# A change to a kernel

A Trainium2 kernel in Tile. Each change is traced through the code before it is run; then its result is given, and at the end why.

## The inputs

From the reference program:

~~~python
D_MODEL = 2048
BATCH = 1
SEQ = 256
DEPTH = 1
HEAD_DIM = 128
SB_HEADS = 6
SB_BLOCK = 128
DIL_GROUPS = ((128, 1), (512, 4), (2048, 16))
DIL_HEADS_PER_GROUP = 2
DIL_HEADS = DIL_HEADS_PER_GROUP * len(DIL_GROUPS)
GLA_HEADS = 4
GLA_DK = 128
GLA_DV = 256
GLA_GATE_RANK = 16
GLA_GATE_TAU = 16.0
GLA_CHUNK = 64
N_BRANCH = 3
D_FF = -(-8 * D_MODEL // (3 * 256)) * 256
N_MOD = 6
EPS = 1e-6
SB_W = SB_HEADS * HEAD_DIM
DIL_W = DIL_HEADS * HEAD_DIM
DIL_OUT_W = DIL_HEADS_PER_GROUP * HEAD_DIM
GLA_QK_W = GLA_HEADS * GLA_DK
GLA_V_W = GLA_HEADS * GLA_DV
IN_SPLITS = (SB_W, SB_W, SB_W, DIL_W, DIL_W, DIL_W, GLA_QK_W, GLA_QK_W, GLA_V_W, GLA_V_W, GLA_GATE_RANK, N_BRANCH * D_MODEL)
IN_WIDTH = sum(IN_SPLITS)
kernel_name = "hybrid_sb_dilated_gla_adaln_block"
_drawn_inputs = setup_inputs
def setup_inputs(seed: int = 0) -> dict:
    key = jax.random.key(seed)
    ks = jax.random.split(key, 20)
    L, D = DEPTH, D_MODEL
    def normal(k, shape, scale):
        return jax.random.normal(k, shape, jnp.float32) * scale
    return {
        "x": normal(ks[0], (BATCH, SEQ, D), 1.0),
        "c": normal(ks[1], (BATCH, D), 1.0),
        "w_ada": normal(ks[2], (L, D, N_MOD * D), 0.5 * D ** -0.5),
        "b_ada": normal(ks[3], (L, N_MOD * D), 0.02),
        "norm1_gain": 1.0 + normal(ks[4], (L, D), 0.02),
        "norm2_gain": 1.0 + normal(ks[5], (L, D), 0.02),
        "w_in": normal(ks[6], (L, D, IN_WIDTH), D ** -0.5),
        "sb_q_gain": 1.0 + normal(ks[7], (L, HEAD_DIM), 0.02),
        "sb_k_gain": 1.0 + normal(ks[8], (L, HEAD_DIM), 0.02),
        "dil_q_gain": 1.0 + normal(ks[9], (L, HEAD_DIM), 0.02),
        "dil_k_gain": 1.0 + normal(ks[10], (L, HEAD_DIM), 0.02),
        "w_gla_a": normal(ks[11], (L, GLA_GATE_RANK, GLA_QK_W), GLA_GATE_RANK ** -0.5),
        "b_gla_a": normal(ks[12], (L, GLA_QK_W), 0.02),
        "gla_out_gain": 1.0 + normal(ks[13], (L, GLA_DV), 0.02),
        "w_br_sb": normal(ks[14], (L, SB_W, D), SB_W ** -0.5),
        "w_br_dil": normal(ks[15], (L, DIL_OUT_W, D), DIL_OUT_W ** -0.5),
        "w_br_gla": normal(ks[16], (L, GLA_V_W, D), GLA_V_W ** -0.5),
        "w_out": normal(ks[17], (L, D, D), D ** -0.5),
        "w_ffn_in": normal(ks[18], (L, D, 2 * D_FF), D ** -0.5),
        "w_ffn_out": normal(ks[19], (L, D_FF, D), D_FF ** -0.5),
    }
def setup_inputs(seed=0):
    import zlib
    import numpy as np
    out = dict(_drawn_inputs(seed))
    spreads = {}
    factors = {'norm1_gain': 8.0,
     'norm2_gain': 8.0,
     'sb_q_gain': 28.673,
     'sb_k_gain': 30.827,
     'dil_q_gain': 8.0,
     'dil_k_gain': 8.0,
     'w_gla_a': 2.965,
     'b_gla_a': 41.957,
     'gla_out_gain': 8.0}
    for name, (base, spread) in spreads.items():
        noise = np.random.default_rng([zlib.crc32(name.encode()), seed]).standard_normal(out[name].shape)
        drawn = base * np.exp(spread * noise) if base else spread * noise
        out[name] = __import__('jax').numpy.asarray(drawn.astype(out[name].dtype))
    for name, factor in factors.items():
        out[name] = (out[name] * factor).astype(out[name].dtype)
    return out
~~~

## The kernel

This version passes the check below. Parts that the changes do not touch are left out, as marked.

~~~python
from contextlib import ExitStack, contextmanager, nullcontext
import numpy as np
import concourse.bass as bass
import concourse.tile as tile
from concourse import mybir
from concourse.masks import make_identity
from concourse._compat import with_exitstack
F32 = mybir.dt.float32
F32R = mybir.dt.float32r
U8 = mybir.dt.uint8
AF = mybir.ActivationFunctionType
ALU = mybir.AluOpType
AX = mybir.AxisListType
P = 128
T = 256
NT = T // P
D = 2048
KC = D // P
DFF = 5632
NB = 512
# ... lines 21 to 27 left out
SEG_SHIFT1, SEG_SCALE1, SEG_GATE1, SEG_SHIFT2, SEG_SCALE2, SEG_GATE2 = range(6)
# ... lines 29 to 32 left out
AHEAD = 4000
WARM = (8, 2, 2, 2, 1, 2, 2, 4)
BADA = 58
RATE_FIRST = 0.8
BLOCKS_X, BLOCKS_Y, BLOCKS_Z = (1, 2, 3, 4), (5, 6, 7, 8), (9, 10, 11, 12, 0)
TWO = 3
VISITS = ((BLOCKS_X, 1, 4, 4, 5), (BLOCKS_Z, 1, 5, 5, 7), (BLOCKS_Y, 3, 7, 7, 9), (BLOCKS_X, 4, 9, 9, 11),
# ... lines 40 to 53 left out
RANK = 16
ROW_N1, ROW_N2, ROW_SBQ, ROW_SBK, ROW_DILQ, ROW_DILK, ROW_GB, ROW_GG = 16, 32, 48, 49, 50, 51, 52, 56
def shape_constants():
    i = np.arange(P)
    low = (i[:, None] > i[None, :]).astype(np.float32)
# ... lines 59 to 68 left out
    for lv in GLA_LEVELS:
        seg = (i[:, None] // (2 * lv)) == (i[None, :] // (2 * lv))
# ... lines 71 to 75 left out
def trunk(ctx: ExitStack, tc: tile.TileContext, I, out):
    nc = tc.nc
    const = ctx.enter_context(tc.tile_pool(name="const", bufs=1))
    slot = ctx.enter_context(tc.tile_pool(name="slot", bufs=1))
    wp = ctx.enter_context(tc.tile_pool(name="wp", bufs=4))
    sp = ctx.enter_context(tc.tile_pool(name="sp", bufs=3))
    away = ctx.enter_context(tc.tile_pool(name="away", bufs=1, space=bass.MemoryType.DRAM))
# ... lines 83 to 85 left out
    def nm(base):
        uid[0] += 1
        return f"{base}_{uid[0]}"
    def S(tag, shape, dtype=F32):
        return slot.tile(shape, dtype, tag=tag, name=nm(tag))
    def small(shape, dtype=F32, bufs=8):
        return sp.tile(shape, dtype, tag="tiny", name=nm("tiny"), bufs=bufs)
    def scr(shape, dtype=F32):
        return sp.tile(shape, dtype, tag="scr", name=nm("scr"))
    def acc_bank(shape=None):
        return psa.tile(shape or [P, NB], F32, tag="acc", name=nm("acc"))
    def misc_bank(shape):
        return psm.tile(shape, F32, tag="misc", name=nm("misc"))
    @contextmanager
    def prio(offset=AHEAD):
        with tc.high_priority(offset=offset):
            start = tc.cur_priority
            yield
            n = tc.cur_priority - start
        tc.cur_priority += n
    state = {"rate": 0.0}
    bg = []
    after = []
# ... lines 109 to 121 left out
        return S(more[i], [P, 2, NB]) if i < len(more) else wp.tile([P, 2, NB], F32, tag="raw", name=nm("raw"))
    def load_weights(src, k0, k1, b, spare=(), ahead=True, late=None):
        parts = []
        step, w = 2, NB
        with prio() if ahead else nullcontext():
            for ka in range(k0, k1, step):
                n = min(step, k1 - ka)
                raw = raw_tile(state.get("load_raws", ()))
                state["load"] = nc.sync.dma_start(raw[:, :n, :], src[b, :, ka : ka + n, :])
                i = len(spare) - (k1 - ka)
                if i >= 0:
                    hi = S(spare[i], [P, step, w], F32R)
                    lo = S(spare[i + 1], [P, step, w], F32R)
                else:
                    hi = wp.tile([P, step, w], F32R, tag="whi", name=nm("whi"), bufs=4)
                    lo = wp.tile([P, step, w], F32R, tag="wlo", name=nm("wlo"), bufs=4)
                if i >= 0 and late is not None:
                    state["casts_after"] = late
                with tc.issue_after(state["casts_after"]) if "casts_after" in state else nullcontext():
                    state["cast"] = nc.scalar.copy(hi[:, :n, :], raw[:, :n, :])
                state["split"] = nc.vector.tensor_tensor(lo[:, :n, :], raw[:, :n, :], hi[:, :n, :].bitcast(F32), op=ALU.subtract)
                parts += [(hi[:, i, :], lo[:, i, :]) for i in range(n)]
        if late is not None:
            state.pop("casts_after", None)
        return parts
    def mm3(ps, lh, ll, rh, rl, start, stop, seeded=False):
        nc.tensor.matmul(ps, lh, rh, start=start, stop=False, skip_group_check=seeded)
        nc.tensor.matmul(ps, lh, rl, start=False, stop=False, skip_group_check=seeded)
        state["mm"] = nc.tensor.matmul(ps, ll, rh, start=False, stop=stop, skip_group_check=seeded)
    def block(pss, act, src, k0, k1, b, base=0, w=None, tiles=range(NT), go_on=False, more=False, seeded=False,
              steps=None, pace=None):
        if w is None:
            w = load_weights(src, k0, k1, b)
        if pace is None:
            pace = 1.0 if tiles[-1] == NT - 1 else 0.0
        for k in range(k0, k1):
            if (k - k0) % 2 == 0:
                tick(state["rate"] * pace)
            if k - k0 == DEFER and later:
                with tc.issue_after(state["mm"].ins), prio():
                    later.pop()()
            if steps and k - k0 in steps:
                with tc.issue_after(state["mm"].ins), prio():
                    steps[k - k0]()
            wh, wl = w[k - k0]
            for t in tiles:
                h, l = act(base + k, t)
                mm3(pss[t], h, l, wh, wl, k == k0 and not go_on, k == k1 - 1 and not more, seeded)
# ... lines 170 to 179 left out
        return (S(tag, [P, 2, NB], F32R) for tag in tags)
    def load_pair(src, p, b0, b1, fast, tags):
        def raw_at(b):
            raw = raw_tile(state.get("more_raws", ()))
            nc.sync.dma_start(raw, src[b, :, 2 * p : 2 * p + 2, :])
            return raw
# ... lines 186 to 192 left out
        def split(src):
# ... lines 194 to 198 left out
            else:
                hi = wp.tile([P, 2, NB], F32R, tag="whi", name=nm("whi"), bufs=4)
                lo = wp.tile([P, 2, NB], F32R, tag="wlo", name=nm("wlo"), bufs=4)
            nc.scalar.copy(hi[:, :n, :], src)
            state["split"] = sub(lo[:, :n, :], src, hi[:, :n, :].bitcast(F32))
            return [(hi[:, i, :], lo[:, i, :]) for i in range(n)]
        with prio():
            if not fast:
                return [split(raw_at(b0)), split(raw_at(b1))]
            r0, r1 = raw_at(b0), raw_at(b1)
            b11, b21 = split(r0)
# ... lines 210 to 212 left out
            (b22,) = split(r1[:, 1:2])
            sub(tb[:, 0], r1[:, 1], ta[:, 0])
            sub(tb[:, 1], r0[:, 1], tb[:, 0])
            t1, t3 = split(ta)
            t2, t4 = split(tb)
            return b11, b21, b22, t1, t3, t2, t4
    def fast_products(src, b0, b1, order, at, sums, own, other, tags, hooks={}, more=False, look=None):
        ws, splits = [], []
        def load(n):
            while len(ws) < min(n, len(order)):
                ws.append(load_pair(src, order[len(ws)][0], b0, b1, order[len(ws)][1], tags))
                splits.append(state["split"])
        soon = AHEAD if hooks or more else 2 * AHEAD
        load(look or (LOOK if hooks else len(order)))
        o = [[own([P, NB]) for _ in range(NT)] for _ in range(2)]
        shared = []
        end = len(order)
        first_fast, last_fast = (f(n for n, (_, fast) in enumerate(order) if fast) for f in (min, max))
        last_plain = max(n for n in range(last_fast) if not order[n][1])
        add = lambda dst, x: nc.vector.tensor_tensor(dst, dst, x, op=ALU.add)
        def merge(half):
            with prio(soon):
                add(o[0][half], (first, third)[half])
                add(o[1][half], u[:, 1 - half])
        for n, (p, fast) in enumerate(order):
            if look:
                state["split"] = splits[min(n + 1, end - 1)]
# ... lines 240 to 244 left out
            if n == 1 and later:
                with tc.issue_after(state["mm"].ins), prio():
                    later.pop()()
            for half in range(2):
                if n == last_fast + 2 + half:
                    merge(half)
            merged = n > last_fast
            if fast:
                if not shared:
                    shared = [other([P, NB]) for _ in range(4)]
# ... lines 255 to 258 left out
                for dst, (h, l), (wh, wl) in zip((p1, o[0][0], o[1][0], p5, p7, p6, o[0][1]), lefts, w):
                    mm3(dst, h, l, wh, wl, n == first_fast and any(dst is x for x in shared), n == last_fast)
            else:
                for c in range(2):
                    for t in range(NT):
                        for k in range(2):
                            h, l = at(2 * p + k, t)
                            closed = n == end - 1 and not more or merged or (c, t) == (1, 1) and n == last_plain
                            mm3(o[c][t], h, l, *w[c][k], n == 0 and k == 0, k == 1 and closed, merged)
            if n == last_fast:
                with prio(soon):
                    u, first, third = S("KC", [P, 2, NB]), S("T6", [P, NB]), scr([P, NB])
                    nc.scalar.copy(first, p1)
                    nc.vector.tensor_tensor(u[:, 0], p6, first, op=ALU.add)
                    nc.vector.tensor_tensor(u[:, 1], p5, u[:, 0], op=ALU.add)
                    nc.vector.tensor_tensor(third, p7, u[:, 0], op=ALU.add)
                    nc.vector.tensor_tensor(u[:, 0], p5, third, op=ALU.add)
        for half in range(2):
            if end <= last_fast + 2 + half:
                merge(half)
        return o
    def split_from_psum(hi, lo, ps):
        nc.scalar.copy(hi, ps)
        nc.vector.tensor_tensor(lo, ps, hi.bitcast(F32), op=ALU.subtract)
    ident = const.tile([P, P], F32, name="ident")
    make_identity(nc, ident)
    made = next(i for i in reversed(nc.cur_bb.bb.instructions) if i.engine == mybir.EngineType.Pool)
    eps_c = const.tile([P, 3], F32, name="eps_c")
    nc.vector.memset(eps_c[:, 2:3], 1.0)
    ones_r = const.tile([P, P], F32R, name="ones_r")
    nc.vector.tensor_copy(ones_r, eps_c[:, 2:3].to_broadcast([P, P]))
    ones = ones_r.bitcast(F32)
    nc.vector.memset(eps_c[:, 0:1], EPS)
    nc.vector.memset(eps_c[:, 1:2], 1.5)
    nc.scalar.preload_act_table_set("natural_log_exp_and_others")
    vec = const.tile([P, BADA + 6 * KC], F32, name="vec")
    pick = const.tile([P, KC], F32R, name="pick")
    nc.vector.tensor_tensor(pick, ident[:, :KC], ident[:, KC : 2 * KC], op=ALU.add)
    def spread(v, quarters, tag, first=False):
# ... lines 298 to 302 left out
        for _ in range(4 if tag == "T6" else 1):
            yield
        def behind():
            return nullcontext() if first else tc.issue_after(state["mm"].ins)
        ps = misc_bank([P, P])
        with behind():
            nc.tensor.transpose(ps, hl.bitcast(F32), ident)
        (nc.vector.tensor_copy if first else nc.scalar.copy)(vT, ps)
        yield
        for q, dst in enumerate(quarters):
            ps = misc_bank([P, NB])
            for j in range(4):
                k = 4 * q + j
                with behind():
                    state["spread"] = nc.tensor.matmul(
                        ps[:, j * P : (j + 1) * P], pick[:, k : k + 1].to_broadcast([P, P]), vT, start=True, stop=True
                    )
            if not first:
                nc.scalar.copy(dst, ps)
                yield
            else:
                state.setdefault("spreads", []).append((dst, ps))
    def rsqrt_parts(ss, inv_n, shape):
        v = small(shape)
        nc.vector.tensor_scalar(v, ss, inv_n, EPS, op0=ALU.mult, op1=ALU.add)
        y = small(shape)
        nc.scalar.activation(y, v, AF.Ln)
        nc.scalar.activation(y, y, AF.Exp, scale=-0.5)
        z = small(shape)
        nc.vector.scalar_tensor_tensor(z, y, y, v, op0=ALU.mult, op1=ALU.mult)
        nc.vector.tensor_scalar(z, z, -0.5, 1.5, op0=ALU.mult, op1=ALU.add)
        return y, z
    def rsqrt(ss, inv_n, shape):
        v = small(shape)
        nc.vector.tensor_scalar(v, ss, inv_n, EPS, op0=ALU.mult, op1=ALU.add)
        y = small(shape)
        nc.scalar.activation(y, v, AF.Ln)
        nc.scalar.activation(y, y, AF.Exp, scale=-0.5)
        z = small(shape)
        nc.vector.tensor_mul(z, y, y)
        nc.vector.tensor_mul(z, z, v)
        nc.vector.tensor_scalar(z, z, -0.5, 1.5, op0=ALU.mult, op1=ALU.add)
# ... lines 345 to 347 left out
    HALF = D // 2
    def columns_of(name):
        return const.tile([P, 2, KC], F32, name=name)
    def load_column(raw, seg, j, half):
        o = (seg * KC + j) * P
        return nc.sync.dma_start(raw, I["ada_t"][o : o + P, half * HALF : (half + 1) * HALF])
    def column_mac(v, seg, j, half, raw):
        o = BADA + seg * KC + j
        part = v[:, 0, j : j + 1]
        return nc.vector.tensor_tensor_reduce(
            out=raw, in0=raw, in1=cB[:, half * HALF : (half + 1) * HALF], scale=1.0,
            scalar=part if half else vec[:, o : o + 1], op0=ALU.mult, op1=ALU.add,
            accum_out=v[:, 1, j : j + 1] if half else part,
        )
    def scaled_gain(v, row, j0, j1):
        dst = v[:, 1, j0:j1]
        nc.vector.scalar_tensor_tensor(dst, dst, 1.0, vec[:, row + j0 : row + j1], op0=ALU.add, op1=ALU.mult)
    ADA_TAGS = ("T4", "T5", "OS0", "OS1", "OS2", "OD")
    FIRST_TAGS = ("OS0", "OS1", "OS2", "OD", "T4", "T5", "A5", "A6")
    queue = {}
    @contextmanager
    def in_order(engines=("PE", "Activation", "DVE")):
        traced = nc.cur_bb.bb.instructions
        n = len(traced)
        yield
        for i in traced[n:]:
            if i.engine.name in engines:
                if i.engine in queue:
                    tc.add_manual_dep(
                        i, queue[i.engine].name,
                        mybir.DependencyInfo(mybir.DependencyClass.NoSync, mybir.DependencyReason.DATA), reason="in_order",
                    )
                queue[i.engine] = i
    mod1 = {SEG_SHIFT1: columns_of("shift1"), SEG_SCALE1: columns_of("scale1")}
    def gains(k):
        return (mod1[seg][:, 1, k : k + 1] for seg in (SEG_SHIFT1, SEG_SCALE1))
    def chunk_macs(k, raws):
        for seg, raw in zip((SEG_SCALE1, SEG_SHIFT1), (raws[:2], raws[2:])):
            for half in range(2):
                column_mac(mod1[seg], seg, k, half, raw[half])
            if seg == SEG_SCALE1:
                scaled_gain(mod1[seg], ROW_N1, k, k + 1)
    def ada_chunks(k0, k1):
        count = 0
        for k in range(k0, k1):
            if k % 4 == 0:
                with tc.issue_after(state["split"].ins if "split" in state else queue[mybir.EngineType.DVE]):
                    normed(state["root"], k, k + 4)
            for seg in (SEG_SCALE1, SEG_SHIFT1):
                for half in range(2):
                    with prio():
                        raw = S(ADA_TAGS[count % len(ADA_TAGS)], [P, HALF])
                        load_column(raw, seg, k, half)
                        with tc.issue_after(queue[mybir.EngineType.DVE]):
                            column_mac(mod1[seg], seg, k, half, raw)
                    count += 1
                    if half and seg == SEG_SCALE1:
                        scaled_gain(mod1[seg], ROW_N1, k, k + 1)
# ... lines 406 to 430 stand in the diff
        while macs:
            mac()
            yield
    xT = [S(f"T{j}", [P, 4, T]) for j in range(4)]
    def silu_of_c():
        c = vec[:, :KC]
        turned = small([P, KC])
        nc.scalar.activation(turned, c, AF.Exp, scale=-1.0)
        nc.vector.tensor_scalar(turned, turned, 1.0, None, op0=ALU.add)
        nc.vector.reciprocal(turned, turned)
        nc.vector.tensor_mul(turned, turned, c)
        return turned
    def squares(j, tag, sums):
        sq = S(tag, [P, 4, T])
        if j < 3:
            nc.scalar.activation(sq, xT[j], AF.Square)
        else:
            nc.scalar.activation(sq[:, :2], xT[j][:, :2], AF.Square)
            nc.vector.tensor_tensor(sq[:, 2:], xT[j][:, 2:], xT[j][:, 2:], op=ALU.mult)
        nc.vector.tensor_tensor(sq[:, :2], sq[:, :2], sq[:, 2:], op=ALU.add)
        for n in range(2):
            nc.tensor.matmul(sums, ones, sq[:, n, :], start=(j, n) == (0, 0), stop=(j, n) == (3, 1))
    def root_of(sums):
        act = nc.scalar.activation
        v, y, z, r = (x for x in S("X0", [P, 4, T]).rearrange("p a t -> a p t"))
        first = xT[0][:, 0, :]
        act(y, sums, AF.Ln, bias=eps_c[:, 0:1], scale=1.0 / D)
        nc.vector.tensor_scalar(v, sums, 1.0 / D, EPS, op0=ALU.mult, op1=ALU.add)
        act(y, y, AF.Exp, scale=-0.5)
        act(z, y, AF.Square)
        nc.vector.tensor_tensor(first, first, y, op=ALU.mult)
        nc.vector.tensor_mul(z, z, v)
        nc.vector.tensor_scalar(z, z, -0.5, 1.5, op0=ALU.mult, op1=ALU.add)
        nc.vector.tensor_tensor(first, first, z, op=ALU.mult)
        nc.vector.tensor_mul(r, y, z)
        return r
    def normed(r, k0, k1):
        x = xT[k0 // 4][:, k0 % 4 : (k1 - 1) % 4 + 1]
        nc.vector.tensor_tensor(x, x, r.unsqueeze(1).to_broadcast([P, k1 - k0, T]), op=ALU.mult)
    def keep_warm(n):
        ps = acc_bank()
        for _ in range(n):
            nc.tensor.matmul(ps, ones_r, wide, start=True, stop=True)
    wide = S("H2", [P, NB], F32R)
    nc.vector.tensor_copy(wide, ones[:, 0:1].to_broadcast([P, NB]))
    hT = ([S(f"H{j}", [P, 4, T], F32R) for j in range(4)], [S(f"H{4 + j}", [P, 4, T], F32R) for j in range(4)])
    def make_h(k, early=False):
        sh, sc = gains(k)
        src = xT[k // 4][:, k % 4, :]
        hf = scr([P, T])
        hi = hT[0][k // 4][:, k % 4, :]
        nc.scalar.activation(hi, src, AF.Identity, bias=sh, scale=sc)
        if early:
            nc.vector.tensor_scalar(hf, src, sc, sh, op0=ALU.mult, op1=ALU.add)
        else:
            nc.scalar.activation(hf, src, AF.Identity, bias=sh, scale=sc)
        nc.vector.tensor_tensor(hT[1][k // 4][:, k % 4, :], hf, hi.bitcast(F32), op=ALU.subtract)
    def h_at(k, t):
        c = slice(t * P, (t + 1) * P)
        return hT[0][k // 4][:, k % 4, c], hT[1][k // 4][:, k % 4, c]
    w_in = I["w_in"]
    A = [None] * 13
    carried = []
    def proj_block(k0, k1, b, w=None, carry=False, steps=None, bank=acc_bank):
        go_on = bool(carried)
        pss = carried.pop() if go_on else [bank([P, NB]) for _ in range(NT)]
        seeded = A[b] is not None and not go_on
        if seeded:
            with prio():
                for t in range(NT):
                    nc.scalar.copy(pss[t], A[b][:, t, :])
        block(pss, h_at, w_in, k0, k1, b, w=w, go_on=go_on or seeded, more=carry, seeded=seeded or go_on, steps=steps)
        if carry:
            carried.append(pss)
            return
        evict(b, pss)
    def evict(b, pss):
        with prio():
            if A[b] is None:
# ... lines 510 to 530 stand in the diff
            lo = wp.tile([P, 2, NB], F32R, tag="wlo", name=nm("wlo"), bufs=4)
            nc.scalar.copy(hi[:, 0], raws[k, b][:, 0])
            parts[k, b] = hi[:, 0, :], lo[:, 0, :]
            parts[k, b, "lows"] = [
                lambda: nc.vector.tensor_tensor(lo[:, 0], raws[k, b][:, 0], hi[:, 0].bitcast(F32), op=ALU.subtract)
            ]
        def cast_two(k, b, single=False):
            hi = wp.tile([P, 2, NB], F32R, tag="whi", name=nm("whi"), bufs=4)
            lo = wp.tile([P, 2, NB], F32R, tag="wlo", name=nm("wlo"), bufs=4)
            for n in (0, 1) if single else (slice(0, 2),):
                nc.scalar.copy(hi[:, n], raws[k, b][:, n])
            for n in range(2):
                parts[k, b + n] = hi[:, n, :], lo[:, n, :]
            parts[k, b, "lows"] = [
                lambda n=n: nc.vector.tensor_tensor(lo[:, n], raws[k, b][:, n], hi[:, n].bitcast(F32), op=ALU.subtract)
                for n in ((0, 1) if single else (slice(0, 2),))
            ]
        def lows(k, b):
            parts[k, b, "lows"].pop(0)()
        def products(k, b, pss, start, stop):
            wh, wl = parts[k, b]
# ... lines 552 to 578 stand in the diff
            next(turned)
            keep_warm(WARM[1])
# ... lines 581 to 597 stand in the diff
                    if k == 2:
                        nc.vector.tensor_scalar(part, row, c, None, op0=ALU.mult)
                    else:
                        nc.vector.scalar_tensor_tensor(part, row, c, part, op0=ALU.mult, op1=ALU.add)
            squares(0, "X1", sums)
            keep_warm(WARM[2])
            squares(1, "X2", sums)
            keep_warm(WARM[3])
# ... lines 606 to 632 stand in the diff
            def start_block(b, k=0):
                if b not in banks:
                    banks[b] = [misc_bank([P, NB]) if b in (3, 4, 11, 12, 6, 7) else acc_bank() for _ in range(NT)]
                products(k, b, banks[b], k == 0, b not in BLOCKS_Y or k == TWO - 1)
            def columns(*which):
                for i in which:
                    seg, half = (SEG_SCALE1, SEG_SHIFT1)[i // 2], i % 2
                    column_mac(mod1[seg], seg, 1, half, rows[4 + i])
# ... lines 641 to 695 stand in the diff
                    make_h(2, True)
                    lows(2, 5)
                    cast_two(2, 7)
# ... lines 699 to 706 stand in the diff
    rs = P**-0.5
    nc.vector.tensor_scalar(qg_sb[:, 0:1], vec[:, ROW_SBQ : ROW_SBQ + 1], rs, None, op0=ALU.mult)
    nc.vector.tensor_scalar(qg_sb[:, 1:2], vec[:, ROW_DILQ : ROW_DILQ + 1], rs, None, op0=ALU.mult)
    chunks, steps = ada_chunks(TWO, KC), 0
    visits = [(b, k0, k1, m0 + (m1 - m0) * (n + 1) / len(bs)) for bs, k0, k1, m0, m1 in VISITS for n, b in enumerate(bs)]
    while steps < 4:
        next(chunks)
# ... lines 714 to 720 stand in the diff
    for _ in chunks:
        pass
# ... lines 723 to 729 stand in the diff
    nc.sync.dma_start(near, I["k_dist"][:, 0:2, :])
    nc.sync.dma_start(far, I["k_dist"][:, 2, :])
    dist = [near[:, 0, :], near[:, 1, :], far]
    lvl = kc[:, 2:4, :].bitcast(U8).rearrange("p a (b c) -> p (a b) c", c=P)
    lvl_f = S("T4", [P, len(GLA_LEVELS) + 1, P])
    nc.sync.dma_start(lvl_f, I["k_lvl"])
    nc.gpsimd.tensor_copy(lvl, lvl_f)
    wga = kc[: 2 * RANK, 4:8, :].rearrange("p a b -> p (a b)")
    for i in range(2):
        nc.sync.dma_start(wga[i * RANK : (i + 1) * RANK, :], I["w_gla_a"])
    def head(c, t):
        return A[c // 4][:, t, (c % 4) * P : (c % 4 + 1) * P]
    def head2(c):
        return A[c // 4][:, :, (c % 4) * P : (c % 4 + 1) * P]
    def heads(b):
        return A[b].rearrange("p t (h d) -> p t h d", d=P)
    def qk_norm(parts):
        n = sum(h1 - h0 for _, h0, h1, _ in parts)
        ss = small([P, NT, n])
        places, o = [], 0
        for b, h0, h1, _ in parts:
            for t in range(NT):
                for h in range(h0, h1):
                    junk = scr([P, P])
                    i = o + h - h0
                    nc.scalar.activation(junk, heads(b)[:, t, h, :], AF.Square, accum_out=ss[:, t, i : i + 1])
            places.append(slice(o, o + h1 - h0))
            o += h1 - h0
        r = rsqrt(ss.rearrange("p t h -> p (t h)"), 1.0 / P, [P, NT * n])
        r = r.rearrange("p (t h) -> p t h", t=NT)
        for (b, h0, h1, _), c in zip(parts, places):
            for t in range(NT):
                v = heads(b)[:, t, h0:h1, :]
                nc.vector.tensor_tensor(
                    v, v, r[:, t, c].unsqueeze(2).to_broadcast([P, h1 - h0, P]), op=ALU.mult
                )
    def qk_turn(parts, behind=None):
        for b, h0, h1, gain in parts:
            for h in range(h0, h1, 2):
                ps = misc_bank([P, NT, 2, P])
                for t in range(NT):
                    for i in range(2):
                        with tc.issue_after(behind) if behind is not None else nullcontext():
                            nc.tensor.transpose(ps[:, t, i, :], heads(b)[:, t, h + i, :], ident)
                nc.scalar.activation(heads(b)[:, :, h : h + 2, :], ps, AF.Copy, scale=gain(h))
    W3 = 3 * P
    osb = None
    sb_q = lambda h: qg_sb[:, 0:1]
    sb_k = lambda h: vec[:, ROW_SBK : ROW_SBK + 1]
    sb_parts = ((0, 0, 4, sb_q), (1, 0, 4, lambda h: sb_q(h) if h < 2 else sb_k(h)), (2, 0, 4, sb_k))
    def stick_breaking():
        os_ = [S(f"OS{j}", [P, 2, 2, T], F32R) for j in range(3)]
        hi = [o[:, 0] for o in os_]
        lo = [o[:, 1] for o in os_]
        both = bias.unsqueeze(1).to_broadcast([P, 2, P])
        live = {}
        def scores(h):
            cq, ck = h, N_SB + h
            z = misc_bank([P, W3])
# ... lines 789 to 791 left out
            nc.vector.tensor_tensor(d, d, both, op=ALU.add)
# ... lines 793 to 795 left out
            nc.scalar.activation(soft, soft, AF.Exp, scale=-1.0)
            nc.scalar.activation(soft, soft, AF.Ln, bias=1.0)
            nc.vector.scalar_tensor_tensor(neg, z, 0.0, soft, op0=ALU.max, op1=ALU.add)
            parts = S(f"T{4 + h % 2}", [P, 2, W3], F32R)
            nc.scalar.copy(parts[:, 0, :], neg)
# ... lines 801 to 803 left out
        def sums(h):
            lb, w, parts = live[h]
            cum = misc_bank([P, W3])
# ... lines 807 to 811 left out
        def output(h):
            w, cv = live[h][1], 2 * N_SB + h
            o = misc_bank([P, T])
# ... lines 815 to 822 left out
    def gla():
        hl = S("T6", [P, KC, 2, RANK], F32R)
        raw = wp.tile([P, KC, RANK], F32, tag="raw", name=nm("raw"))
        with prio():
            nc.sync.dma_start(raw, I["w_a"])
            hi, lo = hl[:, :, 0, :], hl[:, :, 1, :]
            nc.scalar.copy(hi, raw)
            nc.vector.tensor_tensor(lo, raw, hi.bitcast(F32), op=ALU.subtract)
        ps = misc_bank([P, T])
# ... lines 832 to 839 left out
        aT = scr([2 * RANK, T])
        nc.scalar.copy(aT, ps[: 2 * RANK, :])
        for i, b in enumerate((9, 10, 11, 12)):
            steps = {1: lambda: sb_step(2 * i), 3: lambda: sb_step(2 * i + 1)}
            if i == 0:
                steps[2] = lambda: qk_turn(sb_parts[2:], state["mm"].ins)
            proj_block(*LAST[b], b, steps=steps)
        with tc.issue_after(state["mm"].ins), prio():
# ... lines 848 to 851 left out
        for h2 in range(2):
            ps = misc_bank([P, 2, T])
# ... lines 854 to 856 left out
            for i in range(2):
                h = 2 * h2 + i
                nc.scalar.activation(pv[:, h, :], ps[:, i, :], AF.Identity, bias=vec[:, ROW_GB + h : ROW_GB + h + 1])
        nc.scalar.activation(suf, pre, AF.Abs)
        nc.scalar.activation(suf, suf, AF.Exp, scale=-1.0)
# ... lines 862 to 865 left out
        for b, sc in ((9, rs), (10, 1.0)):
            banks = []
            for h2 in range(2):
                ps = misc_bank([P, 2, NT, P])
                for i in range(2):
                    for t in range(NT):
                        nc.tensor.transpose(ps[:, i, t, :], head(4 * b + 2 * h2 + i, t), ident)
                banks.append(ps)
            v = A[b].rearrange("p a (b t) -> p (a b) t", t=T)
            for h2 in range(2):
                nc.scalar.activation(
                    v[:, 2 * h2 : 2 * h2 + 2, :], banks[h2].rearrange("p h t d -> p h (t d)"), AF.Copy, scale=sc
                )
            qk.append(A[b].rearrange("p a b -> p (a b)"))
# ... lines 880 to 885 left out
        def scatter_diagonal():
            for t in range(NT):
                ps = misc_bank([P, N_GLA, P])
                for h in range(N_GLA):
                    nc.tensor.matmul(ps[:, h, :], at(kT, h, t), at(qT, h, t), start=True, stop=True)
                nc.vector.copy_predicated(
                    sc_same[:, t * N_GLA : (t + 1) * N_GLA, :],
                    lvl[:, len(GLA_LEVELS), :].unsqueeze(1).to_broadcast([P, N_GLA, P]), ps
                )
        def scatter(level, f, L):
            n, ns = P - L, P // (2 * L)
            odd = lambda x: x.rearrange("p (s two l) -> p s two l", two=2, l=L)[:, :, 1, :]
            ps = misc_bank([P, NT * N_GLA, P // 2])
# ... lines 899 to 906 left out
            nc.vector.copy_predicated(
                dst, mask.unsqueeze(1).to_broadcast([n, NT * N_GLA, ns, L]),
# ... lines 909 to 911 left out
        for li, L in enumerate(GLA_LEVELS + (P,)):
# ... lines 913 to 915 left out
            nc.scalar.activation(fv[:, :, 0, :], sw[:, :, 0, :], AF.Exp, scale=1.0 / 16.0)
            nc.scalar.activation(fv[:, :, 1, :], pw[:, :, 1, :], AF.Exp, scale=1.0 / 16.0)
            nc.vector.tensor_mul(fv[:, :, 0, :], fv[:, :, 0, :], kw[:, :, 0, :])
            nc.vector.tensor_mul(fv[:, :, 1, :], fv[:, :, 1, :], qw[:, :, 1, :])
            if L < P:
                scatter(li, f, L)
                ns = N_GLA * T // (2 * L)
                nc.vector.tensor_tensor(
                    sw[:, :, 0, :], sw[:, :, 0, :], pw[:, :, 1, L - 1 : L].to_broadcast([P, ns, L]), op=ALU.add
                )
                nc.vector.tensor_tensor(
                    pw[:, :, 1, :], pw[:, :, 1, :], pw[:, :, 0, L - 1 : L].to_broadcast([P, ns, L]), op=ALU.add
                )
            else:
                ps = misc_bank([P, N_GLA, P])
                for h in range(N_GLA):
                    nc.tensor.matmul(ps[:, h, :], at(f, h, 0), at(f, h, 1), start=True, stop=True)
                nc.scalar.copy(sc_cross, ps)
        def vh(h, t):
            return A[11 + h // 2][:, t, (h % 2) * T : (h % 2 + 1) * T]
# ... lines 936 to 1004 left out
                state["rows"] = nc.vector.tensor_scalar(p[:, a:b], p[:, a:b], coef[:, t, h : h + 1], None, op0=ALU.mult)
# ... lines 1006 to 1032 left out
    def columns(seg, v):
        if seg == SEG_SCALE2:
            scaled_gain(v, ROW_N2, 0, KC)
        mod2[seg] = v[:, 1, :]
        yield
    def rows_of(name, v, tags):
        rows = [S(tag, [P, 2 * NB]) for tag in tags]
        quarters = [a[:, c : c + NB] for a in rows for c in (0, NB)]
        yield from spread(v[:, 1, :], quarters, {"gate1": "T6", "gate2": "X0"}[name])
        state[name] = quarters
    def background():
        for seg in (SEG_SHIFT2, SEG_SCALE2, SEG_GATE1, SEG_GATE2):
# ... lines 1045 to 1076 left out
    for j in range(2):
        pss = [acc_bank() for _ in range(NT)]
# ... lines 1079 to 1086 left out
    def gate_block(n, br, steps=None):
        pss = [acc_bank() for _ in range(NT)]
# ... lines 1089 to 1097 left out
    def gate_pair(br, order, own, other, rooms, raws=()):
# ... lines 1099 to 1181 left out
    def transpose_split(src, hi, lo, t, bank=misc_bank):
# ... lines 1183 to 1187 left out
    def y_block(n, banks=(acc_bank, misc_bank, acc_bank)):
# ... lines 1189 to 1191 left out
        ):
            pss = [banks[br]([P, NB]) for _ in range(NT)]
# ... lines 1194 to 1245 left out
        nc.scalar.activation(junk, xr, AF.Square, accum_out=x2ss[:, t, n : n + 1])
# ... lines 1247 to 1256 left out
    def norm2_turn(t, xs):
        c = slice(t * P, (t + 1) * P)
        banks = []
# ... lines 1260 to 1264 left out
        for j, ps in enumerate(banks):
            hf = S(("OD", "T6")[j - 2], [P, 4, P]) if t == 0 and j >= 2 else scr([P, 4, P])
            h2_raw[j, t] = hf
            for i in range(4):
                k = 4 * j + i
                sh, sc = sh2[:, k : k + 1], sc2[:, k : k + 1]
# ... lines 1271 to 1281 left out
    def put_away(n):
        x2_away.append(away.tile([P, NT, NB], F32, tag=f"x2_{n}", name=nm("x2")))
# ... lines 1284 to 1290 left out
    for n in range(3):
        state["rate"] = RATES_OP[n]
        pss = [acc_bank() for _ in range(NT)]
# ... lines 1294 to 1303 left out
    while SEG_SCALE2 not in mod2:
# ... lines 1305 to 1341 left out
    state["raws"], state["tiles"] = 1, 0
# ... lines 1343 to 1420 left out
        for _ in range(n):
# ... lines 1422 to 1440 left out
    block(o[0], act_at, w_fo, REST, KF, 2, go_on=True, seeded=True)
# ... lines 1442 to 1444 left out
    n, pss = 3, o[1]
    w = load_weights(w_fo, CUT, KF, n)
    block(pss, act_at, None, CUT, KF, 0, w=w, tiles=(0,), go_on=True, seeded=True)
# ... lines 1448 to 1469 left out
def kernel(**inputs):
# ... lines 1471 to 1479 left out
    w_in = given["w_in"]
# ... lines 1481 to 1499 left out
~~~

## The check

Each version is built for the chip and then run in the instruction-level simulator with its race detector on. The run must end, and the outputs must be finite and agree with the reference within bounds. A version can fail by a data race, a semaphore race, a deadlock, NaN or inf, wrong values, a read of memory that it has not written, or a refusal by the build. The simulator fills memory that was never written with NaN and refuses most reads of bytes that still belong to an earlier tile. Tile gives a tile its slot at its first write; tiles of one tag take their slots in the order in which the code first writes them, while other ready work may be reordered; a deadlock over slots is found when the kernel is built.

## Change 1, to the kernel above

~~~diff
--- before.py
+++ after.py
@@ -406,25 +406,26 @@
                     if half and seg == SEG_SHIFT1:
                         make_h(k)
                     yield
-    ring = {"tags": ("AR0", "AR1"), "n": 0}
+    ring = {"tags": ("AR0", "AR1", "OD"), "n": 0}
     def araw(shape, dtype=F32):
         ring["n"] += 1
         return S(ring["tags"][ring["n"] % len(ring["tags"])], shape, dtype)
     macs = []
     def mac():
         v, seg, j, half, raw, done = macs.pop(0)
-        with tc.issue_after(state["split"].ins):
+        with tc.issue_after(state["mm"].ins):
             column_mac(v, seg, j, half, raw)
         if done is not None:
             after.append(done)
     def ada_segment_steps(v, seg, done):
         for j in range(KC):
             for half in range(2):
-                while len(macs) >= len(ring["tags"]) - ring.get("spare", len(ring["tags"]) > 3):
+                while len(macs) >= len(ring["tags"]) - ring.get("spare", len(ring["tags"]) > 2):
                     mac()
                 raw = araw([P, HALF])
-                with prio(), tc.issue_after(state["loads_after"]) if "loads_after" in state else nullcontext():
-                    load_column(raw, seg, j, half)
+                with tc.issue_after(state["loads_after"]) if "loads_after" in state else nullcontext():
+                    with prio(), tc.issue_after(state["mm"].ins):
+                        load_column(raw, seg, j, half)
                 macs.append((v, seg, j, half, raw, done if (j, half) == (KC - 1, 1) else None))
                 yield
     def last_macs():
@@ -510,21 +511,35 @@
                 A[b] = S(f"A{b}", [P, NT, NB])
             for t in range(NT):
                 nc.scalar.copy(A[b][:, t, :], pss[t])
+    pending = []
+    def visit(k0, k1, b, bank, carry):
+        pss = [bank([P, NB]) for _ in range(NT)]
+        with prio():
+            for t in range(NT):
+                nc.scalar.copy(pss[t], A[b][:, t, :])
+        w = load_weights(w_in, k0, k1, b)
+        with tc.issue_after(state["cast"].ins):
+            for _ in range(min(2, len(pending))):
+                evict(*pending.pop(0))
+        block(pss, h_at, w_in, k0, k1, b, w=w, go_on=True, more=carry, seeded=True)
+        (carried if carry else pending).append(pss if carry else (b, pss))
     def first_chunks():
         rows = [S(tag, [P, 4, 2 * P] if i < 4 else [P, HALF]) for i, tag in enumerate(FIRST_TAGS)]
         raws, parts = {}, {}
         def load_mods(k, which):
             for i in which:
                 load_column(rows[4 * k + i], (SEG_SCALE1, SEG_SHIFT1)[i // 2], k, i % 2)
-        def load_two(k, b, single=False):
-            raw = raws[k, b] = wp.tile([P, 2, NB], F32, tag="raw", name=nm("raw"))
+        def raw_at(tag):
+            return S(tag, [P, 2, NB]) if tag else wp.tile([P, 2, NB], F32, tag="raw", name=nm("raw"))
+        def load_two(k, b, single=False, tag=None):
+            raw = raws[k, b] = raw_at(tag)
             for n in range(2) if single else (slice(0, 2),):
                 if single:
                     nc.sync.dma_start(raw[:, n, :], w_in[b + n, :, k, :])
                 else:
                     nc.sync.dma_start(raw, w_in[b : b + 2, :, k, :].rearrange("b p c -> p b c"))
-        def load_one(k, b):
-            raw = raws[k, b] = wp.tile([P, 2, NB], F32, tag="raw", name=nm("raw"))
+        def load_one(k, b, tag):
+            raw = raws[k, b] = raw_at(tag)
             nc.sync.dma_start(raw[:, 0, :], w_in[b, :, k, :])
         def cast_one(k, b):
             hi = wp.tile([P, 2, NB], F32R, tag="whi", name=nm("whi"), bufs=4)
@@ -552,27 +567,29 @@
             for i, l, r in ((0, 0, wh), (1, 1, wh), (2, 0, wl)):
                 for t in range(NT):
                     nc.tensor.matmul(pss[t], h_at(k, t)[l], r, start=start and i == 0, stop=stop and i == 2)
-        def x_in(j, a, b):
-            nc.sync.dma_start(xT[j][:, a:b], I["x_t"][:, 4 * j + a : 4 * j + b, :])
-        def mods_in(j, a, b):
-            nc.sync.dma_start(rows[j][:, a:b], I["ada_0"][:, 4 * j + a : 4 * j + b, :])
         nc.sync.dma_start(vec, I["k_vec"])
         for j in range(4):
             nc.sync.dma_start(xT[j], I["x_t"][:, 4 * j : 4 * j + 4, :])
         for j, a, b in ((0, 0, 4), (1, 0, 4), (2, 0, 4), (3, 0, 2), (3, 2, 4)):
             nc.sync.dma_start(rows[j][:, a:b], I["ada_0"][:, 4 * j + a : 4 * j + b, :])
         load_two(0, 1, True)
-        for b in (3, 9, 11):
-            load_two(0, b)
+        load_two(0, 3)
         load_mods(1, (0, 1))
+        load_two(0, 9)
+        load_mods(1, (2, 3))
+        load_two(0, 11)
         spare = acc_bank()
         def keep_warm(n):
             for _ in range(n):
                 nc.tensor.matmul(spare, ones_r, wide, start=True, stop=True)
         with in_order():
             csil = silu_of_c()
-            near1 = small([P, 1])
-            nc.vector.tensor_scalar(near1, vec[:, BADA + SEG_SCALE1 * KC : BADA + SEG_SCALE1 * KC + 1], 1.0, None, op0=ALU.add)
+            gain = vec[:, ROW_N1 : ROW_N1 + 1]
+            o = [BADA + seg * KC for seg in (SEG_SCALE1, SEG_SHIFT1)]
+            near = small([P, 1])
+            nc.vector.scalar_tensor_tensor(near, vec[:, o[0] : o[0] + 1], 1.0, gain, op0=ALU.add, op1=ALU.mult)
+            diag = scr([P, P])
+            nc.vector.tensor_scalar(diag, ident, gain, None, op0=ALU.mult)
             keep_warm(WARM[0])
             turned = spread(csil, [cB[:, q * NB : (q + 1) * NB] for q in range(4)], "KC", True)
             next(turned)
@@ -581,17 +598,13 @@
             for _ in turned:
                 pass
             sums = acc_bank([P, T])
-            mods = [acc_bank([P, 1]) for _ in range(2)]
+            mods = acc_bank([P, 2 * P])
             part = S("T6", [P, 2 * P])
-            def by_pe(lhs, k, stop=False):
-                for i in range(2):
-                    c = slice(i * P, (i + 1) * P)
-                    nc.tensor.matmul(
-                        mods[i], lhs[:, c], eps_c[:, 2:3] if k is None else csil[:, k : k + 1], start=k == 0, stop=stop
-                    )
+            def by_pe(lhs, rhs, k, stop=False):
+                nc.tensor.matmul(mods, lhs, rhs, start=k == 0, stop=stop)
             def on_pe(*ks):
                 for k in ks:
-                    by_pe(rows[k // 4][:, k % 4, :], k)
+                    by_pe(csil[:, k : k + 1].to_broadcast([P, P]), rows[k // 4][:, k % 4, :], k)
             def on_dve(*ks):
                 for k in ks:
                     row, c = rows[k // 4][:, k % 4, :], csil[:, k : k + 1]
@@ -606,27 +619,33 @@
             squares(2, "AR0", sums)
             keep_warm(WARM[4])
             squares(3, "AR1", sums)
-            on_dve(2, 3)
+            on_dve(2, 3, 6, 7)
             on_pe(0, 1)
             r = state["root"] = root_of(sums)
-            keep_warm(WARM[5])
-            on_pe(4, 5)
-            on_dve(6, 7)
-            keep_warm(WARM[6])
-            on_pe(8, 9)
+            on_pe(4, 5, 8, 9, 10, 11)
+            on_dve(14, 15)
+            on_pe(12, 13)
+            by_pe(ones, part, None, True)
             for dst, ps in state["spreads"]:
                 nc.scalar.copy(dst, ps)
-            on_dve(10, 11)
-            on_pe(12, 13)
-            by_pe(part, None)
-            on_pe(14)
-            by_pe(rows[3][:, 3, :], 15, True)
+            load_one(0, 0, "X1")
+            load_two(0, 5, tag="X2")
+            load_two(0, 7, tag="AR0")
+            load_two(1, 5, tag="AR1")
+            load_two(1, 7, tag="KC")
+            rows.extend(S(tag, [P, HALF]) for tag in FIRST_TAGS[:4])
+            load_mods(2, range(4))
+            load_two(2, 5, tag="KD")
+            load_two(2, 7)
             cast_two(0, 1, True)
             lows(0, 1)
-            sh, sc = (mod1[seg][:, 1, 0:1] for seg in (SEG_SHIFT1, SEG_SCALE1))
-            nc.vector.scalar_tensor_tensor(sc, mods[0], near1, vec[:, ROW_N1 : ROW_N1 + 1], op0=ALU.add, op1=ALU.mult)
-            o = BADA + SEG_SHIFT1 * KC
-            nc.vector.tensor_tensor(sh, mods[1], vec[:, o : o + 1], op=ALU.add)
+            for i, seg in enumerate((SEG_SCALE1, SEG_SHIFT1)):
+                col = slice(i * P, (i + 1) * P)
+                nc.vector.tensor_tensor_reduce(
+                    out=part[:, col], in0=mods[:, col], in1=ident if i else diag, scale=1.0,
+                    scalar=vec[:, o[1] : o[1] + 1] if i else near, op0=ALU.mult, op1=ALU.add,
+                    accum_out=mod1[seg][:, 1, 0:1],
+                )
             keep_warm(WARM[7])
             make_h(0, True)
             banks = {}
@@ -641,55 +660,48 @@
                     if i == 1:
                         scaled_gain(mod1[seg], ROW_N1, 1, 2)
             lows(0, 1)
-            load_one(0, 0)
-            load_mods(1, (2, 3))
             cast_two(0, 3)
             lows(0, 3)
-            load_two(0, 5)
+            columns(0)
             cast_two(0, 9)
-            lows(0, 9)
-            load_two(0, 7)
-            normed(r, 1, 4)
             start_block(1)
             evict(1, banks[1])
+            lows(0, 9)
+            columns(1)
             cast_two(0, 11)
+            start_block(2)
             lows(0, 11)
-            load_two(1, 5)
-            columns(0, 1)
-            start_block(2)
+            columns(2)
+            cast_one(0, 0)
             evict(2, banks[2])
             start_block(3)
+            lows(0, 0)
+            columns(3)
+            normed(r, 1, 2)
+            cast_two(0, 5)
             evict(3, banks[3])
-            cast_one(0, 0)
-            lows(0, 0)
-            load_two(1, 7)
-            rows.extend(S(tag, [P, HALF]) for tag in FIRST_TAGS[:4])
-            load_mods(2, range(4))
-            columns(2, 3)
             start_block(4)
+            lows(0, 5)
+            make_h(1, True)
+            cast_two(0, 7)
             evict(4, banks[4])
             start_block(9)
+            lows(0, 7)
             evict(9, banks[9])
-            cast_two(0, 5)
-            lows(0, 5)
-            load_two(2, 5)
             start_block(10)
+            cast_two(1, 5)
             evict(10, banks[10])
-            cast_two(0, 7)
-            lows(0, 7)
-            load_two(2, 7)
             start_block(11)
+            lows(1, 5)
+            normed(r, 2, 4)
+            cast_two(1, 7)
             evict(11, banks[11])
-            make_h(1, True)
             start_block(12)
+            lows(1, 7)
             evict(12, banks[12])
-            cast_two(1, 5)
-            lows(1, 5)
             start_block(0)
+            chunk_macs(2, rows[8:12])
             evict(0, banks[0])
-            cast_two(1, 7)
-            lows(1, 7)
-            chunk_macs(2, rows[8:12])
             for k in range(TWO):
                 if k == 2:
                     cast_two(2, 5)
@@ -699,8 +711,8 @@
                     lows(2, 7)
                 for b in BLOCKS_Y:
                     start_block(b, k)
-        for b in BLOCKS_Y:
-            evict(b, banks[b])
+        evict(5, banks[5])
+        pending.extend((b, banks[b]) for b in (6, 8, 7))
     with prio(30000):
         first_chunks()
     qg_sb = const.tile([P, 2], F32, name="qgains")
@@ -714,7 +726,8 @@
         steps += 1
     state["load_raws"] = ("X1", "X2", "AR0", "AR1", "KC", "KD")
     for n, (b, k0, k1, until) in enumerate(visits):
-        proj_block(k0, k1, b, carry=n == len(visits) - 1, bank=(acc_bank, misc_bank)[n % 2 if n < len(visits) - 1 else 0])
+        last = n == len(visits) - 1
+        visit(k0, k1, b, acc_bank if last or n % 2 == 0 else misc_bank, last)
         while steps < 4 * (until - TWO):
             next(chunks, None)
             steps += 1
@@ -723,7 +736,8 @@
     kc = S("KC", [P, 8, P])
     low_r, bias = S("T3", [P, P], F32R), kc[:, 1, :]
     low = S("T5", [P, P])
-    nc.sync.dma_start(low, I["k_low"])
+    with prio():
+        nc.sync.dma_start(low, I["k_low"])
     nc.scalar.copy(low_r, low)
     nc.sync.dma_start(bias, I["k_bias"])
     near, far = S("KD", [P, 2, 3 * P]), S("X0", [P, 3 * P])
~~~

### Trace

1. Hunks, in order.
- Ring: tags gain "OD", the `spare` default fires above 2 tags, `column_mac` and `load_column` sit in `issue_after(state["mm"].ins)`.
- New `pending` and `visit`; `load_two`/`load_one` take a slot tag.
- `x_in` and `mods_in` go; loads are reordered; `near` and `diag` replace `near1`.
- `mods` becomes one acc bank [P, 256], with operands swapped in `by_pe`.
- PE/DVE shares of the 16 chunks change; loads go to X1, X2, AR0, AR1, KC, KD; the chunk 0 modulation is taken from a diagonal.
- Casts, lows, columns and evicts are interleaved anew; 6, 8, 7 stay pending.
- Visits use `visit`; `low` is loaded under `prio()`.

2. Chunk shares. `on_dve(2, 3, 6, 7)` and `on_dve(14, 15)` give 2, 3, 6, 7, 14, 15. `on_pe` gives 0, 1, 4, 5, 8 to 13. All 16 occur once. Chunk 2 initialises `part` first; chunk 0 is the first matmul, so `start=k == 0` opens the group, and `by_pe(ones, part, None, True)` closes it.

3. Algebra of `mods`. With lhsT = csil column broadcast to [P, P], every output partition holds sum_p c[p]·row[p, n]; `ones` adds the partition sum of `part`. Multiplying by `ident` and summing along n leaves column p on partition p. For scale, `diag` is ident·gain and the initial value is (b+1)·gain, so the result is (1+b+m)·gain, as the removed expression gave. For shift it is b+m. The reduce has one PSUM input, which the Trainium skill's PSUM page allows, and an SBUF output.
The output overwrites `part` only after `mods`, which needed it, is complete. Operand types stay fp32 on both sides, N = 256.

4. PSUM seeds. Does the half-bank `mods` leave clear bits that a seeded matmul meets? The PSUM page says `first_mm` clears the whole bank's bits and only written columns are set. Before any seed, blocks 5 to 8 open [P, 512] groups with `k == 0`. Blocks 5 and 8 hold four acc tiles at once, 6 and 7 four misc tiles, which with eight banks in all means four of each. So all eight banks have every bit set when visits begin. Closed.

5. New loads. X1, X2, AR0, AR1 held squares, whose matmuls come earlier; KC held the spread's tile. Each raw is 4 KiB, the size of `sq` and of the `load_raws` tiles that already use all six tags. Only `[:, 0]` of X1 is written by `load_one`, and `cast_one` with its low reads only that. (2,7) is the fifth "raw" tile in four slots and waits for `lows(0, 1)`, independent of that load.
`rows[8:12]` reuse OS0, OS1, OS2, OD after the 16 chunks are consumed. A5, A6 hold rows 6 and 7 until `columns(2)`, `columns(3)`, before A5 or A6 is made.

6. Weight slots, four whi. Casts: #1 (0,1), #2 (0,3), #3 (0,9), #4 (0,11), #5 (0,0), #6 (0,5), #7 (0,7), #8 (1,5), #9 (1,7). #5 follows `start_block(2)`, so #1 is free. #6 is written before `start_block(4)`, which still reads #2. Does in-order ACT make a cycle?
`start_block(4)` needs PE order, #2's cast and lows, and two misc banks besides block 3's; these were freed by the cB copies. None lies behind #6. Then #6 proceeds.

7. #7 waits for 9 and 10. Their acc banks come from blocks 1 and 2, whose evicts precede #6 and #7; their lows precede too. #8 waits for 11 and 12: misc banks from 3 and 4, with `evict(3)` and `evict(4)` ahead of #8 on ACT. #9 waits for block 0: its acc banks come from 9, and `evict(9)` is ahead of #8; its part is `lows(0, 0)`. `lows(0, 7)` and `lows(1, 7)` wait similarly on DVE, but the awaited PE work needs no later DVE result. No cycle closes. #10 and #11 follow the k=0 products of Y.

8. Chunk 1 and later data. `normed(r, 1, 2)` precedes `make_h(1, True)`, and `columns(0)` to `columns(3)` precede it with the gain applied at i == 1. `normed(r, 2, 4)` covers 2 and 3; `ada_chunks` takes over at k = 4.

9. `visit` by hand. Visit 0 (b=1, acc) uses 5's banks, already evicted; it pops 6 and 8, appends 1. Visit 1 (b=2, misc) uses 6's banks, pops 7 and 1, appends 2. Visit 2 (b=3, acc) has 8's banks, pops 2. Thereafter one entry is pending, with banks of the other pool or, at the last visit, at most two of four acc. Blocks 6 to 8 are first visited after X and Z, so A[6..8] exist. The last visit pops the one entry left and appends only to `carried`, which `proj_block` takes. An evict follows its visit's last cast; even a fifth cast would wait only for this block's matmuls, whose seeds use banks evicted before this visit. `state["cast"]` is set by `load_weights` just before. Acyclic.

10. Ring. With three tags, `spare` is 1, so two macs stay unissued and the new load takes the third slot: no tile is reused before its mac is in the code. `issue_after` adds edges only to instructions on the given instruction's engine; a PE matmul therefore adds none to a DVE mac or an SP load. Data dependencies remain tracked. `state["mm"]` is set by the visits, before any printed use at a nonzero rate.

11. Does "OD" meet another long-lived tile? `norm2_turn` takes OD late. Other users of OD and any later assignment to `ring["tags"]` are in left-out lines. A ring load that waits for a long OD tile could, through the code order of misc banks in `spread`, close a cycle; the printed lines show none.

12. Remainder. `diag` holds one of three scr slots until the reduce; the printed work in between takes none. `prio()` around `low` alters priority only; T5's first-write order stays. No new tag or larger slot appears, so space does not grow.

13. Weighing. The riskiest new accesses are the early casts #6 to #9; they close because each awaited `start_block` needs only evicts ahead of the cast on ACT. The remaining risk is a slot cycle over OD in unseen lines. The forecast is that the version passes.

Verdict before the run: it passes the check (chance of passing: 73 in 100).

### Result

The version passed the check. It also gave the right result on a Trainium2 chip.

## Why change 1 passed

A near version deadlocked:

~~~text
DeadlockException: Deadlock detected!
Tile X0_44_220 (needed by I-221, InstActivation from kernel.py::458) is waiting for a slot of tag 'X0' of pool 'slot' (bufs=1); all of that tag's slots are held by X0_30_146.
Tile OD_53_258 (needed by I-262, InstDMACopy from kernel.py::353) is waiting for a slot of tag 'OD' of pool 'slot' (bufs=1); all of that tag's slots are held by OD_18_110.
Tile raw_55_265 (needed by I-266, InstDMACopy from kernel.py::540) is waiting for a slot of tag 'raw' of pool 'wp' (bufs=4); all of that tag's slots are held by raw_23_125, raw_24_128, raw_25_132, raw_26_136.
[cut]
~~~

From that version to this one:

~~~diff
--- before.py
+++ after.py
@@ -589,6 +589,6 @@
             near = small([P, 1])
             nc.vector.scalar_tensor_tensor(near, vec[:, o[0] : o[0] + 1], 1.0, gain, op0=ALU.add, op1=ALU.mult)
-            diag = S("X0", [P, 2, P])
-            nc.vector.tensor_scalar(diag[:, 0], ident, gain, None, op0=ALU.mult)
+            diag = scr([P, P])
+            nc.vector.tensor_scalar(diag, ident, gain, None, op0=ALU.mult)
             keep_warm(WARM[0])
             turned = spread(csil, [cB[:, q * NB : (q + 1) * NB] for q in range(4)], "KC", True)
@@ -643,5 +643,5 @@
                 col = slice(i * P, (i + 1) * P)
                 nc.vector.tensor_tensor_reduce(
-                    out=part[:, col], in0=mods[:, col], in1=ident if i else diag[:, 0], scale=1.0,
+                    out=part[:, col], in0=mods[:, col], in1=ident if i else diag, scale=1.0,
                     scalar=vec[:, o[1] : o[1] + 1] if i else near, op0=ALU.mult, op1=ALU.add,
                     accum_out=mod1[seg][:, 1, 0:1],
~~~

The place that could most easily have broken is the scratch for `diag`. It is first written near the start of the `in_order()` block and last read by the `tensor_tensor_reduce` that forms chunk 0's modulation.

`root_of` runs between those two points and makes its own tile with `S("X0", [P, 4, T])`. The `slot` pool has one slot per tag.

The near version wrote `diag = S("X0", [P, 2, P])`. Its message says that X0_44_220, needed by the activation I-221, waits while X0_30_146 holds the slot. X0_30_146 is `diag`, the only X0 tile that the repair moves, and I-221 is `act(y, sums, AF.Ln, ...)`, the first write of `root_of`'s tile.

Releasing `diag` needs the reduce. `in_order()` puts the reduce behind `root_of`'s vector instructions, such as `nc.vector.tensor_tensor(first, first, y, op=ALU.mult)`, and those need y. The cycle is therefore closed. The waits for OD and raw are likely consequences.

The line that prevents it is `diag = scr([P, P])`. Tag "scr" has three slots in `sp`. The printed work between write and reduce makes no other scr tile, and `make_h(0, True)`, which does, comes after the reduce. The deciding rule comes from the message and the code: a tile waits at its first write until its tag has a free slot.

The trace in hindsight. The forecast was right. Step 12 decided it: `diag` holds one of three scr slots until the reduce. It did not ask what a one-slot tag would do across `root_of`, and step 13 ranked the casts as riskier.

Step 10 is false in "two macs stay unissued and the new load takes the third slot". The loop runs while `len(macs) >= 3 - 1`, so one mac at most is unissued when the new tile is made. Two are waiting only after the append. Step 11 is also inexact in placing the other users of OD in left-out lines: the printed `FIRST_TAGS` and `ADA_TAGS` name OD too, though those tiles are short-lived.

Steps 11 and 12 rested partly on left-out lines: later users of OD, and the start of `spread`. The pass settles that neither closes a slot cycle in the build; the chip's right result is separate evidence.

To carry over. When a change adds a scratch tile that lives across a helper call inside an in-order section, check that the helper makes no tile of the same one-slot tag before the scratch's last read.
